# A change to a kernel

A Trainium2 kernel in raw Bass. Each change is traced through the code before it is run; then its result is given, and at the end why.

## The inputs

From the reference program:

~~~python
D_MODEL = 1024
BATCH = 1
SEQ = 512
DEPTH = 1
DEC_BATCH = 1
DEC_SEQ = 512
PAST_LEN = 128
MIX_WIDTH = D_MODEL
MLA_WIDTH = MIX_WIDTH // 2
POOL_WIDTH = MIX_WIDTH - MLA_WIDTH
N_HEADS = 8
QK_NOPE_DIM = 64
QK_ROPE_DIM = 32
QK_HEAD_DIM = QK_NOPE_DIM + QK_ROPE_DIM
V_HEAD_DIM = MLA_WIDTH // N_HEADS
Q_LORA_RANK = D_MODEL // 4
KV_LORA_RANK = D_MODEL // 8
ROPE_THETA = 10000.0
Q_BLOCK = 128
POOL_WINDOWS = (2, 4, 8, 16)
N_POOL_GROUPS = len(POOL_WINDOWS)
POOL_GROUP_DIM = POOL_WIDTH // N_POOL_GROUPS
IN_WIDTH = Q_LORA_RANK + KV_LORA_RANK + QK_ROPE_DIM + POOL_WIDTH
D_FF = 2816
CONV_WIDTH = 3
PLE_DIM = 256
EPS = 1e-6
kernel_name = 'hybrid_mla_pool_encoder'
_drawn_inputs = setup_inputs
def setup_inputs(seed: int = 0) -> dict:
    key = jax.random.key(seed)
    ks = jax.random.split(key, 24)
    f32 = jnp.float32
    def nrm(k, shape, fan_in):
        return jax.random.normal(k, shape, f32) * (fan_in ** -0.5)
    def gain(k, shape):
        return 1.0 + 0.05 * jax.random.normal(k, shape, f32)
    L = DEPTH
    return {
        'x_prompt': jax.random.normal(ks[0], (BATCH, SEQ, D_MODEL), f32),
        'x_sample': jax.random.normal(ks[1], (DEC_BATCH, DEC_SEQ, D_MODEL), f32),
        'p_prompt': jax.random.normal(ks[2], (DEPTH, BATCH, SEQ, PLE_DIM), f32),
        'p_sample': jax.random.normal(ks[3], (DEPTH, DEC_BATCH, DEC_SEQ, PLE_DIM), f32),
        'norm1': gain(ks[4], (L, D_MODEL)),
        'w_in': nrm(ks[5], (L, D_MODEL, IN_WIDTH), D_MODEL),
        'q_a_norm': gain(ks[6], (L, Q_LORA_RANK)),
        'w_q_b': nrm(ks[7], (L, Q_LORA_RANK, N_HEADS, QK_HEAD_DIM), Q_LORA_RANK),
        'kv_a_norm': gain(ks[8], (L, KV_LORA_RANK)),
        'w_kv_b': nrm(ks[9], (L, KV_LORA_RANK, N_HEADS, QK_NOPE_DIM + V_HEAD_DIM), KV_LORA_RANK),
        'pool_w': nrm(ks[10], (L, N_POOL_GROUPS, POOL_GROUP_DIM, POOL_GROUP_DIM), POOL_GROUP_DIM),
        'pool_scale': gain(ks[11], (L, POOL_WIDTH)),
        'w_out': nrm(ks[12], (L, MIX_WIDTH, D_MODEL), MIX_WIDTH),
        'norm2': gain(ks[13], (L, D_MODEL)),
        'w_up': nrm(ks[14], (L, D_MODEL, 2 * D_FF), D_MODEL),
        'conv_w': nrm(ks[15], (L, CONV_WIDTH, 2 * D_FF), CONV_WIDTH),
        'conv_b': 0.02 * jax.random.normal(ks[16], (L, 2 * D_FF), f32),
        'w_down': nrm(ks[17], (L, D_FF, D_MODEL), D_FF),
        'norm3': gain(ks[18], (L, D_MODEL)),
        'w_ple_gate': nrm(ks[19], (L, D_MODEL, D_MODEL), D_MODEL),
        'b_ple_gate': 0.02 * jax.random.normal(ks[20], (L, D_MODEL), f32),
        'w_ple_proj': nrm(ks[21], (L, PLE_DIM, D_MODEL), PLE_DIM),
        'final_norm': gain(ks[22], (D_MODEL,)),
    }
def setup_inputs(seed=0):
    import zlib
    import numpy as np
    out = dict(_drawn_inputs(seed))
    spreads = {}
    factors = {'q_a_norm': 8.0,
     'kv_a_norm': 8.0,
     'conv_b': 18.047,
     'norm3': 200.0,
     'b_ple_gate': 200.0,
     'pool_scale': 8.0,
     'norm2': 6.879,
     'p_prompt': 2.794,
     'p_sample': 2.796,
     'w_ple_gate': 3.976,
     'w_ple_proj': 2.785}
    for name, (base, spread) in spreads.items():
        noise = np.random.default_rng([zlib.crc32(name.encode()), seed]).standard_normal(out[name].shape)
        drawn = base * np.exp(spread * noise) if base else spread * noise
        out[name] = __import__('jax').numpy.asarray(drawn.astype(out[name].dtype))
    for name, factor in factors.items():
        out[name] = (out[name] * factor).astype(out[name].dtype)
    return out
~~~

## The kernel

This version passes the check below. Parts that the changes do not touch are left out, as marked.

~~~python
from contextlib import ExitStack
import numpy as np
import concourse.bass as bass
from concourse import mybir
F32 = mybir.dt.float32
F32R = mybir.dt.float32r
ACT = mybir.ActivationFunctionType
ALU = mybir.AluOpType
AX_X = mybir.AxisListType.X
P = 128
D = 1024
S = 512
NSEQ = 2
KT = D // P
TT = S // P
Q_RANK, KV_RANK, ROPE, NOPE, V_DIM, HEADS = 256, 128, 32, 64, 64, 8
# ... lines 17 to 19 left out
UB = S + 2 * PAD
FF = 2816
# ... lines 22 to 29 left out
T_IN, T_POOL, T_ATT, T_OUT = 0, 8, 9, 17
T_UP = T_OUT + NSEQ * KT
T_DN = T_UP
T_GATE = T_DN + NSEQ * FT
B_X, B_KV, B_Q, B_X2, B_X3 = 0, 2, 4, 6, 8
BANK = {"1": 0, "2": 0, "6": 1, "7": 1, "4": 1, "5": 2, "3": 2}
FRESH = ("1", "6", "5")
# ... lines 37 to 44 stand in the diff
            return ctx.enter_context(nc.sbuf_tensor(name, shape, dt))
        def sem(name):
            return ctx.enter_context(nc.semaphore(name))
        par = sb("par", [P, LINE * -(-NPAR // LINE)])
        XT = sb("XT", [P, NSEQ * KT * S])
        XH = sb("XH", [P, NSEQ, KT, S], F32R)
        XL = sb("XL", [P, NSEQ, KT, S], F32R)
        xt = XT[:, :].rearrange("p (s k t) -> p s k t", s=NSEQ, k=KT)
# ... lines 53 to 56 left out
        WH = sb("WH", [P, 2, KT, P], F32R)
        WL = sb("WL", [P, 2, KT, P], F32R)
# ... lines 59 to 63 left out
        SF = sb("SF", [P, LINE * -(-5124 // LINE)])
        with ExitStack() as tail:
            TL = tail.enter_context(nc.sbuf_tensor("TL", [P, 14 * D], F32))
        GHL = sb("GHL", [P, 2, 2, NSEQ, S], F32R)
        WDHL = sb("WDHL", [P, 2, 2, D], F32R)
# ... lines 69 to 90 left out
        SG = SF[:, 0:2048].rearrange("p (f s t) -> p f s t", f=2, s=NSEQ)
        CV = SF[:, 2048:3072].rearrange("p (s t) -> p s t", s=NSEQ)
        M5C = SF[:, 3072:4096].rearrange("p (f t) -> p f t", f=2)
        E1 = SF[:, 4096:5120].rearrange("p (f t) -> p f t", f=2)
        RAW = [WR, TL[:, 12 * D:14 * D].rearrange("p (a k m) -> p a k m", a=2, k=KT)]
        def quarter(f, r):
            return RAW[f][:, r // 2, 4 * (r % 2):4 * (r % 2) + 4, :]
# ... lines 98 to 113 stand in the diff
        flat_g = GHL[:, :, :, :, :].rearrange("p a c s t -> p a (c s) t")
# ... lines 115 to 121 stand in the diff
        sq3 = [SF[:, 2052:2564], SF[:, 2564:3076]]
        ptok = TL[:, 8 * D:10 * D].rearrange("p (s t d) -> p s t d", s=NSEQ, t=TT)
        PLR = SF[:, 3076:3588].rearrange("p (a k m) -> p a k m", a=2, k=2)
        GZ = SF[:, 3588:4612].rearrange("p (a t) -> p a t", a=2)
        GS = [SF[:, 4612:5124], SF[:, 1540:2052]]
        PLH = WDHL[:, 0].rearrange("p k (a m) -> p a k m", m=P)
        PLL = WDHL[:, 1].rearrange("p k (a m) -> p a k m", m=P)
# ... lines 129 to 131 left out
        ps = [ctx.enter_context(nc.psum_tensor(f"ps{b}", [P, 512], F32)) for b in range(8)]
# ... lines 133 to 148 left out
        w_hi, w_lo, rot_done = sem("w_hi"), sem("w_lo"), sem("rot_done")
# ... lines 150 to 162 left out
        s_ready, max_ready, exp_done, rc_ready, dr_ready = (sem(n) for n in (
# ... lines 164 to 166 left out
        wo_ready, x2_ready, sq_mul, sq_sum = sem("wo_ready"), sem("x2_ready"), sem("sq_mul"), sem("sq_sum")
        sq_zero = sem("sq_zero")
        x2_out = xt_spilled + [sem(f"x2_out{i}") for i in range(2)]
        pt_out = sem("pt_out")
        t_ready, tp_ready, b_hi, b_lo = (sem(n) for n in ("t_ready", "tp_ready", "b_hi", "b_lo"))
        raw_in = [[sem(f"raw_in{f}{r}") for r in range(2)] for f in range(2)]
        ws_ready, uw_hi, uw_lo = sem("ws_ready"), sem("uw_hi"), sem("uw_lo")
        m_done, m_copied, m_summed = sem("m_done"), sem("m_copied"), sem("m_summed")
        tap1, tap0, conv_done, silu_done, g_ready = (sem(n) for n in (
            "tap1", "tap0", "conv_done", "silu_done", "g_ready"))
        cp_ready = sem("cp_ready")
        g_hi, g_lo, dn_tile, dn_ready, dn_free = (sem(n) for n in ("g_hi", "g_lo", "dn_tile", "dn_ready", "dn_free"))
# ... lines 179 to 188 left out
        def mm3(pe, out, wh, wl, xh, xl, first, last, skip=False):
            pe.matmul(out, wh, xh, start=first, stop=False, skip_group_check=skip)
            pe.matmul(out, wh, xl, start=False, stop=False, skip_group_check=skip)
            return pe.matmul(out, wl, xh, start=False, stop=last, skip_group_check=skip)
# ... lines 193 to 200 left out
        def split_kv_lo(dve, n, count):
            dve.wait_ge(w_hi, count + 1)
            for c in range(2):
                hi, lo = (v[:, slot(n), c, :].rearrange("p (h d) -> p h d", h=2) for v in (WH, WL))
                ins = dve.tensor_tensor(lo, WR[:, slot(n), 0:2, c * NOPE:(c + 1) * NOPE], hi.bitcast(F32), ALU.subtract)
            ins.then_inc(w_lo, 1)
        def split_w_hi(act, n, free, count, cols=KT, base=0):
# ... lines 208 to 210 left out
        def split_w_lo(dve, n, count, cols=KT, base=0):
# ... lines 212 to 214 left out
        def windows(eng, g, s, steps):
# ... lines 216 to 221 left out
            cur, lo, hi = u, 0, UB
            for k in range(g + 1):
                left, right = (1, 0) if k == 0 else (1 << (k - 1), 1 << (k - 1))
                lo, hi = lo + left, hi - right
# ... lines 226 to 241 left out
            eng.tensor_tensor(PD[:, s, g, S - PAD:S], e1, u[:, S:S + PAD], ALU.subtract).then_inc(diff_ready[s], 1)
# ... lines 243 to 247 left out
        def _(sp):
# ... lines 249 to 259 left out
            def load_in(n):
                sp.wait_ge(w_lo, n - 1)
# ... lines 262 to 273 left out
            sp.wait_ge(w_lo, T_POOL - 1)
            sp.dma_start(WR[:, slot(T_POOL), 4:8, :], w["pool_w"].rearrange("g c d -> c g d")).then_inc(poolw_in, 16)
            with sp.Fori(0, HEADS // 2) as i:
                sp.wait_ge(w_lo, i * 2 + (T_ATT - 1))
# ... lines 278 to 280 left out
                sp.wait_ge(w_lo, i * 2 + T_ATT)
                sp.dma_start(WR[:, slot(T_ATT + 1), 0:2, :], w["w_kv_b"][:, bass.ds(i * 2, 2), :]).then_inc(wkv_in, 16)
            def load_out(n):
                m = (n - T_OUT) % KT
                sp.wait_ge(w_lo, n - 1)
                sp.dma_start(WR[:, slot(n), :, :], wtile(w["w_out"][:, m * P:(m + 1) * P])).then_inc(ring_in[slot(n)], 16)
# ... lines 287 to 292 stand in the diff
                sp.dma_start(xt_dram[:, cols], XT[:, cols]).then_inc(x2_out[piece], 16)
            for n in range(T_OUT, T_OUT + 4):
                load_out(n)
            sp.wait_ge(q_proj, 2 * HEADS)
            sp.wait_ge(k_proj, HEADS)
            sp.wait_ge(v_proj, HEADS)
            sp.dma_start(ptok[:, 0], p_in[0].rearrange("(t p) d -> p t d", p=P)).then_inc(p_in_sem, 16)
            sp.dma_start(ptok[:, 1], p_in[1].rearrange("(t p) d -> p t d", p=P)).then_inc(p_in_sem, 16)
            for q in range(4):
                if q % 2 == 0:
                    sp.wait_ge(o_ready, HEADS - 1 + q // 2)
# ... lines 304 to 310 stand in the diff
            for n in range(T_OUT + KT + 2, T_OUT + KT + 4):
                load_out(n)
            store_x2(0, 0, 0, KT)
# ... lines 314 to 338 stand in the diff
            for q in range(4):
                sp.dma_start(XT[:, q * 2048:(q + 1) * 2048], xt_dram[:, q * 2048:(q + 1) * 2048]).then_inc(xt_back[q], 16)
            def up_block(i, f, more=True):
                base = 7 * f
                if more:
                    sp.wait_ge(uw_lo, i * 14 + (base + UP_COUNT["7"]))
                    load_raw(i + 1, f, 0)
                    load_raw(i + 1, f, 2)
                    sp.wait_ge(uw_lo, i * 14 + (base + UP_COUNT["3"]))
# ... lines 348 to 352 left out
                if more:
                    sp.wait_ge(uw_lo, i * 14 + (base + UP_COUNT["4"]))
# ... lines 355 to 358 left out
            def load_down(s, k, c, first=False):
                j = s * FT + c
                if not first:
                    sp.wait_ge(w_lo, k + (T_DN + j - 1))
# ... lines 363 to 371 left out
            sp.wait_ge(uw_lo, last * 14 + 7)
            load_down(0, 0, 0, first=True)
            load_down(0, 0, 1, first=True)
            sp.wait_ge(m_summed, 3 * FT - 2)
# ... lines 376 to 384 left out
            sp.wait_ge(pt_out, 16)
# ... lines 386 to 421 left out
        def _(pe):
# ... lines 423 to 499 left out
            def project_k(i, s, free, count):
# ... lines 501 to 503 left out
                bank = 0 if i or s else 1
# ... lines 505 to 507 left out
            def values(i, s):
                bank = 7 if i else 4 + s
# ... lines 510 to 629 left out
            def out_tile(s, i, c, fresh=False, first=False):
                n = T_OUT + s * KT + c
                pe.wait_ge(w_lo, i * 4 + (n + 1))
                if not fresh:
                    pe.wait_ge(x2_ready, i * 4 + (s * KT + c - 3))
                for e, k in enumerate([4, 5, 6, 7, 0, 1, 2, 3]):
                    if first and k == 0:
                        weigh(HEADS // 2 - 1, 1, range(TT))
                    if first and k == 3:
                        pe.wait_ge(o_lo, HEADS - 1)
                    ins = mm3(pe, ps[c][:, :], WH[:, slot(n), k, :], WL[:, slot(n), k, :],
                              XH[:, s, k, :], XL[:, s, k, :], e == 0, e == KT - 1)
                ins.then_inc(wo_ready, 1)
# ... lines 643 to 648 left out
            pe.wait_ge(qf_ready, 2 * HEADS)
            for m in range(KT):
                out_tile(0, m // 4, m % 4, fresh=m < 4, first=m == 0)
                if m == 1:
                    pe.wait_ge(pt_ready, 8 * HEADS)
                    turn_p(0)
                if m == 2:
                    pe.wait_ge(o_norm, HEADS)
                    pe.wait_ge(rr_copied, HEADS)
                    turn_p(1)
            pe.wait_ge(o_lo, HEADS)
# ... lines 660 to 667 left out
            def product(kind, f, k_slot, ks=range(4), fresh=False):
                hi, lo = MOVE[kind]
                wh, wl = up_w(WH, k_slot), up_w(WL, k_slot)
                for k in ks:
                    if fresh:
                        pe.wait_ge(b_lo, PIECE[kind] + k + 1)
                    ins = mm3(pe, ps[4 * f + BANK[kind]][:, :], wh[:, k, :], wl[:, k, :], hi[:, k, :], lo[:, k, :],
# ... lines 675 to 690 stand in the diff
                    pe.wait_ge(uw_lo, i * 14 + (base + UP_COUNT[kind]))
                    if kind == "1":
                        pe.wait_ge(conv_done, i * 8 + (before + 1))
                    if kind == "6":
                        pe.wait_ge(conv_done, i * 8 + (before + 4))
                    if kind == "5":
                        pe.wait_ge(conv_done, i * 8 + (before + 3))
                    if kind == "2":
                        pe.wait_ge(m_copied, copy_at(0, i, f, True))
                    if kind == "7":
                        pe.wait_ge(m_summed, sum_at(1, i, f, True))
                    if kind == "4":
                        pe.wait_ge(m_summed, sum_at(2, i, f, True))
                    product(kind, f, UP_SLOT[kind])
            def down(s, q, c, first=False, last=False):
                j = s * FT + c
                pe.wait_ge(w_lo, q + (T_DN + j + 1))
                pe.wait_ge(g_lo, q + (j + 1))
                for m in range(KT):
                    if first and s:
                        pe.wait_ge(dn_free, m + 1)
                    elif first and m in (0, 4, 5):
                        pe.wait_ge(conv_done, {0: 4 * FT - 4, 4: 4 * FT - 1, 5: 4 * FT}[m])
                    ins = mm3(pe, ps[m][:, :], WH[:, slot(T_DN + j), m, :], WL[:, slot(T_DN + j), m, :],
                              GH[:, slot(j), :], GL[:, slot(j), :], first, last)
                    if last:
# ... lines 717 to 736 stand in the diff
            for s in range(NSEQ):
                down(s, 0, 0, first=True)
                down(s, 0, 1)
# ... lines 740 to 744 left out
            def gate(k):
                s, m = divmod(k, KT)
                n, c = T_GATE + k, k % 2
                pe.wait_ge(w_lo, n + 1)
                if k >= 2:
                    pe.wait_ge(gz_ready, k - 1)
                else:
                    pe.wait_ge(dn_free, KT + c + 1)
                for a in range(KT):
                    if m == 0:
                        pe.wait_ge(b_lo, 28 + s * KT + a + 1)
                    ins = mm3(pe, ps[c][:, :], WH[:, slot(n), a, :], WL[:, slot(n), a, :],
                              XH[:, s, a, :], XL[:, s, a, :], a == 0, a == KT - 1)
                ins.then_inc(gate_ready, 1)
                pe.wait_ge(pl_lo, k + 1)
                if k >= 2:
                    pe.wait_ge(gp_ready, k - 1)
                else:
                    pe.wait_ge(dn_free, KT + 4 + c + 1)
                for a in range(2):
                    ins = mm3(pe, ps[4 + c][:, :], PLH[:, c, a, :], PLL[:, c, a, :],
# ... lines 766 to 804 left out
        def _(act):
# ... lines 806 to 871 left out
            def k_split(i, s):
# ... lines 873 to 875 left out
                bank = 0 if i or s else 1
# ... lines 877 to 962 left out
            def diff_hi(q):
                g, s = 3 - q // 2, q % 2
                act.wait_ge(diff_ready[s], 4 - g)
                act.activation(XH[:, s, 4 + g, :], PD[:, s, g, :], ACT.Copy).then_inc(d_hi, 1)
# ... lines 967 to 996 left out
            def ring_hi(n, more, free, count):
                act.wait_ge(ring_in[slot(n)], more * 8 + 16 * ((n - T_OUT) // 2 + 1))
                split_w_hi(act, n, free, count)
            def piece_hi(out, raw, free, count):
                act.wait_ge(free, count)
                act.activation(out, raw, ACT.Copy).then_inc(b_hi, 1)
            def up_hi(raw, free, count, slot_free, slot_count, k_slot):
                act.wait_ge(free, count)
                act.wait_ge(slot_free, slot_count)
                act.activation(up_w(WH, k_slot), raw, ACT.Copy).then_inc(uw_hi, 1)
            for m in range(KT):
                ring_hi(T_OUT + m + 2, 0, wo_ready, m + 1)
                if m == 3:
                    for a in range(4):
                        act.wait_ge(p_tr_ready, a + 1)
# ... lines 1012 to 1023 stand in the diff
            up_hi(quarter(1, 1), raw_in[1][1], 32, wo_ready, 2 * KT, 3)
            def copy_m1(i, f, steady=True):
# ... lines 1026 to 1037 stand in the diff
                act.activation(out, ps[4 * f + bank][:, :], ACT.Identity, scale=taps_of(1, val, f), bias=taps_of(3, val, f)).then_inc(tap1, 1)
            def gate0(i, f, steady=True):
                act.wait_ge(cp_ready, i + 1)
                act.wait_ge(m_done, done_at("2", i, f, steady))
# ... lines 1042 to 1098 stand in the diff
            val0(0, 1, False)
            silu(0, 1, 1)
            def up_block(i, f, more=True):
                n, raws = i + f, 4 * (1 - f)
                copy_m1(i, f)
                up_hi(quarter(f, 2), ws_ready, i * 8 + (4 * f + 3), m_done, i * 14 + up_at("1", f), UP_SLOT["7"])
                up_hi(quarter(f, 1), ws_ready, i * 8 + (4 * f + 4), m_done, i * 14 + up_at("6", f), UP_SLOT["3"])
# ... lines 1106 to 1125 left out
            def g_split(q, j):
                act.wait_ge(g_in[slot(j)], q * 8 + 16 * (j // 2 + 1))
                act.activation(GH[:, slot(j), :], GR[:, slot(j), :], ACT.Copy).then_inc(g_hi, 1)
# ... lines 1129 to 1143 left out
            def x3_hi_of(k):
                s, m = divmod(k, KT)
                act.wait_ge(dn_free, k + 1)
                act.activation(XH[:, s, m, :], xt[:, s, m, :], ACT.Copy,
                               scale=par[:, N3 + m:N3 + m + 1]).then_inc(b_hi, 1)
# ... lines 1149 to 1220 left out
        def _(dve):
            def f32(v):
                return v.bitcast(F32)
# ... lines 1224 to 1353 left out
            def k_low(i, s):
                bank = 0 if i or s else 1
# ... lines 1356 to 1456 left out
            def add_out(s, m):
                dve.wait_ge(wo_ready, s * KT + m + 1)
                dve.tensor_tensor(xt[:, s, m, :], xt[:, s, m, :], ps[m % 4][:, :], ALU.add).then_inc(x2_ready, 1)
            def norm_x2(s, m):
                dve.wait_ge(rb_ready, B_X2 + s + 1)
                piece = s * (1 + m // 4 + m // 7)
                dve.wait_ge(x2_out[piece], 16 if piece > 1 else 32)
                dve.scalar_tensor_tensor(xt[:, s, m, :], xt[:, s, m, :], par[:, N2 + m:N2 + m + 1], ps[4 + s][:, :],
                                         ALU.mult, ALU.mult).then_inc(t_ready, 1)
            def piece_lo(kind, k, raw):
                dve.wait_ge(b_hi, PIECE[kind] + k + 1)
                hi, lo = MOVE[kind]
                dve.tensor_tensor(lo[:, k, :], raw, f32(hi[:, k, :]), ALU.subtract).then_inc(b_lo, 1)
            def up_lo(raw, k_slot, count):
                dve.wait_ge(uw_hi, count)
                dve.tensor_tensor(up_w(WL, k_slot), raw, f32(up_w(WH, k_slot)), ALU.subtract).then_inc(uw_lo, 1)
# ... lines 1473 to 1477 left out
            for m in range(KT):
                add_out(0, m)
                split_w_lo(dve, T_OUT + m + 2, T_OUT + m + 2)
            for h in range(2):
                dve.wait_ge(xt_back[2 + h], 16)
            for m in range(KT):
                add_out(1, m)
                if m < KT - 2:
                    split_w_lo(dve, T_OUT + KT + m + 2, T_OUT + KT + m + 2)
# ... lines 1487 to 1536 stand in the diff
                val, bank = c % 2, (0, 3, 2, 1)[c]
                out = (SG[:, f, 0], CV[:, 1], SG[:, f, 1], CV[:, 0])[c]
                dve.wait_ge(tap1, i * 8 + (4 * f + c + 1))
                dve.scalar_tensor_tensor(out[:, 1:S], ps[4 * f + bank][:, 0:S - 1], taps_of(0, val, f), out[:, 1:S],
                                         ALU.mult, ALU.add).then_inc(tap0, 1)
            def tap_right(i, f, c):
                val, bank = c % 2, (0, 3, 2, 1)[c]
                out = (SG[:, f, 0], CV[:, 1], SG[:, f, 1], CV[:, 0])[c]
                dve.wait_ge(tap0, i * 8 + (4 * f + c + 1))
                dve.scalar_tensor_tensor(out[:, 0:S - 1], ps[4 * f + bank][:, 1:S], taps_of(2, val, f), out[:, 0:S - 1],
                                         ALU.mult, ALU.add).then_inc(conv_done, 1)
            def product(i, f, s):
# ... lines 1549 to 1580 stand in the diff
            tap_right(0, 0, 1)
            tap_left(0, 0, 2)
            up_lo(quarter(0, 1), 3, 15)
            tap_right(0, 0, 2)
            tap_left(0, 0, 3)
            up_lo(quarter(0, 0), 0, 16)
# ... lines 1587 to 1629 left out
            def g_low(q, j):
                dve.wait_ge(g_hi, q + (j + 1))
                dve.tensor_tensor(GL[:, slot(j), :], GR[:, slot(j), :], f32(GH[:, slot(j), :]), ALU.subtract).then_inc(g_lo, 1)
# ... lines 1633 to 1654 left out
            def add_down(k):
                s, m = divmod(k, KT)
                dve.wait_ge(dn_ready, k + 1)
                if m % 4 == 0:
                    dve.wait_ge(xt_back[2 * s + m // 4], 32)
                dve.tensor_tensor(xt[:, s, m, :], xt[:, s, m, :], ps[m][:, :], ALU.add).then_inc(dn_free, 1)
            def x3_low(k):
                s, m = divmod(k, KT)
                dve.wait_ge(b_hi, 28 + k + 1)
                dve.scalar_tensor_tensor(XL[:, s, m, :], xt[:, s, m, :], par[:, N3 + m:N3 + m + 1], f32(XH[:, s, m, :]),
                                         ALU.mult, ALU.subtract).then_inc(b_lo, 1)
            def p_low(s):
                for k in range(2):
                    dve.wait_ge(p_hi, 4 + 2 * s + k + 1)
                    dve.tensor_tensor(PL[:, k, s, :], PTR[:, 2 * s + k, :], f32(PH[:, k, s, :]), ALU.subtract).then_inc(p_lo, 1)
# ... lines 1670 to 1693 left out
            def ple_low(k):
                dve.wait_ge(pl_hi, k + 1)
                dve.tensor_tensor(PLL[:, k % 2], PLR[:, k % 2], f32(PLH[:, k % 2]), ALU.subtract).then_inc(pl_lo, 1)
            def gate(k):
# ... lines 1698 to 1709 left out
                dve.tensor_tensor(xt[:, s, m, :], xt[:, s, m, :], GS[c], ALU.add).then_inc(x4_ready, 1)
# ... lines 1711 to 1754 left out
        def _(pool):
# ... lines 1756 to 1799 left out
            def add_turned(n):
                pool.wait_ge(q_step, n + 1)
                pool.wait_ge(qf_ready, n + 1)
                pool.tensor_tensor(QF[NOPE:HEAD, n % 2, :], QF[NOPE:HEAD, n % 2, :], QTMP[NOPE:HEAD, :],
                                   ALU.add).then_inc(q_rot, 1)
# ... lines 1805 to 1835 left out
            def squares(s, m, ready, count, done):
                pool.wait_ge(ready, count)
                pool.tensor_tensor(SQT, xt[:, s, bass.ds(m, 1), :], xt[:, s, bass.ds(m, 1), :], ALU.mult).then_inc(sq_mul, 1)
                pool.wait_ge(sq_mul, done)
                pool.tensor_tensor(SQ[:, s, :], SQ[:, s, :], SQT, ALU.add).then_inc(sq_sum, 1)
                pool.wait_ge(sq_sum, done)
            pool.wait_ge(p_tr, 8 * HEADS)
            pool.memset(SQ[:, :, :], 0.0).then_inc(sq_zero, 1)
            pool.wait_ge(sq_zero, 1)
            def place_taps(i, first=False):
                if not first:
# ... lines 1847 to 1854 stand in the diff
            root(B_X2, 4, 4)
# ... lines 1856 to 1877 stand in the diff
                    pool.wait_ge(raw_in[f][r], i * 32 + 32)
                pool.wait_ge(uw_lo, i * 14 + (wide - 8))
                combine(s1_buf(f), quarter(f, 2), quarter(f, 3), ALU.add, n + (base + 1))
                pool.wait_ge(uw_lo, i * 14 + (wide - 4))
                combine(S2, s1_buf(f), quarter(f, 0), ALU.subtract, n + (base + 2))
                combine(quarter(f, 2), quarter(f, 0), quarter(f, 2), ALU.subtract, n + (base + 3))
                pool.wait_ge(uw_lo, i * 14 + (wide + 1))
# ... lines 1885 to 1893 left out
            pool.wait_ge(g_ready, 4 * NPAIR)
            pool.memset(SQ[:, :, :], 0.0).then_inc(sq_zero, 1)
            pool.wait_ge(sq_zero, 2)
            for k in range(NSEQ * KT):
                s = k // KT
                pool.wait_ge(x3_sq, k + 1)
                pool.tensor_tensor(SQ[:, s, :], SQ[:, s, :], sq3[k % 2], ALU.add).then_inc(sq_sum, 1)
# ... lines 1901 to 1938 left out
~~~

## The check

Each version is built for the chip and then run in the instruction-level simulator with its race detector on. The run must end, and the outputs must be finite and agree with the reference within bounds. A version can fail by a data race, a semaphore race, a deadlock, NaN or inf, wrong values, a read of memory that it has not written, or a refusal by the build. The simulator fills memory that was never written with NaN and refuses most reads of bytes that still belong to an earlier tile.

## Change 1, to the kernel above

~~~diff
--- before.py
+++ after.py
@@ -37,8 +37,9 @@
 STEADY = ("1", "6", "5", "2", "7", "3", "4")
 UP_SLOT = {"1": 0, "6": 1, "5": 2, "2": 3, "7": 0, "3": 1, "4": 2}
 UP_COUNT = {"2": 1, "1": 2, "6": 3, "5": 4, "7": 5, "3": 6, "4": 7}
-ENTRY = ("1", "2", "5", "6", "7", "3", "4")
-PIECE = {"1": 0, "2": 4, "5": 8, "6": 12, "7": 16, "3": 20, "4": 24}
+ENTRY = ("1", "5", "6", "2", "7", "3", "4")
+PIECE = {"1": 0, "2": 4, "b": 8, "3": 12, "5": 16, "6": 20, "7": 24, "4": 28}
+WHOLE_DONE = (1, 2, 4, 8)
 def encoder(nc, x, p_in, w, y, consts):
     with ExitStack() as ctx:
         def sb(name, shape, dt=F32):
@@ -98,16 +99,16 @@
         def s1_buf(f):
             return (RB[:, :], R[:, 1, :])[f].rearrange("p (k m) -> p k m", k=4)
         S2 = R[:, 0, :].rearrange("p (k m) -> p k m", k=4)
-        def entry_at(kind, f):
-            return 2 * ENTRY.index(kind) + f + 1
+        def entry_at(kind):
+            return 3 if kind == "1" else 8 + ENTRY.index(kind)
         def up_at(kind, f):
             return 7 * f + STEADY.index(kind) + 1
         def done_at(kind, i, f, steady):
-            return i * 14 + up_at(kind, f) if steady else entry_at(kind, f)
+            return i * 14 + up_at(kind, f) if steady else entry_at(kind)
         def copy_at(k, i, f, steady):
-            return i * 4 + (2 * f + k + 1) if steady else 2 * k + f + 1
+            return i * 4 + (2 * f + k + 1) if steady else 2 * k + 2
         def sum_at(k, i, f, steady):
-            return i * 6 + (3 * f + k + 1) if steady else 2 * k + f + 1
+            return i * 6 + (3 * f + k + 1) if steady else 2 * k + 2
         def up_w(v, k):
             return v[:, 1 - k // 2, 4 * (k % 2):4 * (k % 2) + 4, :]
         flat_c = CHL[:, :, :, :, :].rearrange("p a c s t -> p (a c s t)")[:, 0:4096].rearrange("p (a k t) -> p a k t", a=2, k=4)
@@ -115,7 +116,10 @@
         flat_w = WDHL[:, :, :, :].rearrange("p a c t -> p a (c t)").rearrange("p a (k t) -> p a k t", k=4)
         MOVE = {"1": (XH[:, 0, 0:4], XL[:, 0, 0:4]), "2": (XH[:, 0, 4:8], XL[:, 0, 4:8]),
                 "5": (XH[:, 1, 0:4], XL[:, 1, 0:4]), "3": (XH[:, 1, 4:8], XL[:, 1, 4:8]),
+                "b": (flat_c[:, 0], flat_c[:, 1]),
                 "6": (flat_g[:, 0], flat_g[:, 1]), "7": (flat_w[:, 0], flat_w[:, 1]), "4": (flat_c[:, 0], flat_c[:, 1])}
+        RAWE = TL[:, 0:2 * D].rearrange("p (a k m) -> p a k m", a=2, k=KT)
+        EWH, EWL = (WDHL[:, a].rearrange("p v (k m) -> p v k m", k=KT) for a in range(2))
         PTS = TL[:, 10 * D:12 * D].rearrange("p (a t) -> p a t", a=4)
         PTR = SF[:, 2048:4096].rearrange("p (a t) -> p a t", a=4)
         GH, GL = GHL[:, 0, :, 0, :], GHL[:, 1, :, 0, :]
@@ -287,6 +291,9 @@
             def load_raw(i, f, r):
                 cols = bass.ds(i * 2 * P + (f * P + (r // 2) * FF), P)
                 sp.dma_start(quarter(f, r), w["w_up"][4 * P * (r % 2):4 * P * (r % 2 + 1), cols].rearrange("(k p) m -> p k m", p=P)).then_inc(raw_in[f][r % 2], 16)
+            def load_first(r):
+                sp.dma_start(RAWE[:, r // 2, 4 * (r % 2):4 * (r % 2) + 4, :], w["w_up"][4 * P * (r % 2):4 * P * (r % 2 + 1), (r // 2) * FF:(r // 2) * FF + P].rearrange(
+                    "(k p) m -> p k m", p=P)).then_inc(raw_in[0][r % 2], 16)
             def store_x2(piece, s, a, b):
                 cols = slice((s * KT + a) * S, (s * KT + b) * S)
                 sp.wait_ge(x2_ready, s * KT + b)
@@ -304,7 +311,12 @@
                 sp.dma_start(XT[:, q * 2048:(q + 1) * 2048], xt_dram[:, q * 2048:(q + 1) * 2048]).then_inc(xt_back[q], 16)
             for r in range(4):
                 load_raw(0, 1, r)
-            for n in range(T_OUT + 4, T_OUT + KT + 2):
+            for n in range(T_OUT + 4, T_OUT + 6):
+                load_out(n)
+            sp.wait_ge(s_ready, 8 * HEADS)
+            for r in range(4):
+                load_first(r)
+            for n in range(T_OUT + 6, T_OUT + KT + 2):
                 load_out(n)
             sp.wait_ge(p_hi, 4)
             sp.dma_start(pt_dram, TL[:, 10 * D:12 * D]).then_inc(pt_out, 16)
@@ -314,25 +326,20 @@
             for n in range(T_OUT + KT + 4, T_OUT + 2 * KT):
                 load_out(n)
             store_x2(1, 1, 0, 4)
-            sp.wait_ge(w_lo, T_UP - 1)
-            load_raw(0, 0, 2)
-            load_raw(0, 0, 3)
-            sp.wait_ge(w_lo, T_UP)
-            load_raw(0, 0, 0)
-            load_raw(0, 0, 1)
             store_x2(2, 1, 4, 7)
             store_x2(3, 1, 7, 8)
+            sp.wait_ge(uw_lo, 7)
+            sp.wait_ge(w_lo, T_UP)
+            for r in (1, 0, 2, 3):
+                load_raw(1, 0, r)
             def store_g(i, f):
                 sp.wait_ge(g_ready, i * 4 + (2 * f + 2))
                 sp.dma_start(g_dram[:, bass.ds(i * 4 * S + f * 2 * S, 2 * S)],
                              SG[:, f].rearrange("p s t -> p (s t)")).then_inc(g_out[f], 16)
-            sp.wait_ge(ws_ready, 6)
-            for r, f, count in ((0, 0, 1), (0, 1, 8), (2, 0, 9), (2, 1, 10), (1, 0, 11), (1, 1, 12), (3, 0, 13), (3, 1, 14)):
+            for r, count in ((0, 10), (2, 12), (1, 13), (3, 14)):
                 sp.wait_ge(uw_lo, count)
-                if count == 8:
-                    sp.wait_ge(ws_ready, 8)
-                load_raw(1, f, r)
-            sp.wait_ge(b_lo, 28)
+                load_raw(1, 1, r)
+            sp.wait_ge(b_lo, 32)
             store_g(0, 0)
             for piece in range(4):
                 sp.wait_ge(x2_out[piece], 16 if piece > 1 else 32)
@@ -675,16 +682,26 @@
                               kind in FRESH and k == 0, k == 3, skip=True)
                 if ks[-1] == 3:
                     ins.then_inc(m_done, 1)
-            def entry(kind, f, ks=range(4)):
-                idx = 2 * ENTRY.index(kind) + f
-                pe.wait_ge(uw_lo, idx + 1)
+            def whole(c, ks=range(KT)):
+                s, val = divmod(c, 2)
+                pe.wait_ge(uw_lo, 7 if val else 3)
+                pe.wait_ge(x2_ready, KT + c + 5)
+                for k in ks:
+                    pe.wait_ge(b_lo, KT * s + k + 1)
+                    hi, lo = (XH[:, s, k, :], XL[:, s, k, :]) if s == 0 or k >= 4 else (v[:, k, :] for v in MOVE["b"])
+                    ins = mm3(pe, ps[c][:, :], EWH[:, val, k, :], EWL[:, val, k, :], hi, lo, k == 0, k == KT - 1)
+                if ks[-1] == KT - 1:
+                    ins.then_inc(m_done, 4 if c == 3 else 1)
+            def entry(kind):
+                idx = ENTRY.index(kind)
+                pe.wait_ge(uw_lo, 8 + idx)
                 if kind == "2":
-                    pe.wait_ge(m_copied, copy_at(0, 0, f, False))
+                    pe.wait_ge(m_copied, copy_at(0, 0, 1, False))
                 if kind in ("7", "3"):
-                    pe.wait_ge(m_summed, sum_at(1, 0, f, False))
+                    pe.wait_ge(m_summed, sum_at(1, 0, 1, False))
                 if kind == "4":
-                    pe.wait_ge(m_summed, sum_at(2, 0, f, False))
-                product(kind, f, idx % 4, ks, fresh=f == 0)
+                    pe.wait_ge(m_summed, sum_at(2, 0, 1, False))
+                product(kind, 1, idx % 4, fresh=True)
             def up(i, f):
                 base, before = 7 * f, 4 * f - 8
                 for kind in STEADY:
@@ -717,20 +734,22 @@
                         ins.then_inc(dn_ready, 1)
                 if not last:
                     ins.then_inc(dn_tile, 1)
-            entry("1", 0, range(0, 2))
+            whole(0, range(0, 2))
             pe.wait_ge(sq_sum, 2 * KT - 1)
             pe.wait_ge(x_sq, 2 * TT + 1)
             for t in range(TT):
                 pe.matmul(ps[6][:, TT + t:TT + t + 1], SQ[:, 1, t * P:(t + 1) * P], ones[:, 0:1], start=True, stop=False)
                 ins = pe.matmul(ps[6][:, TT + t:TT + t + 1], SQT[:, t * P:(t + 1) * P], ones[:, 0:1], start=False, stop=True)
             ins.then_inc(ss_ready, 1)
-            entry("1", 0, range(2, 4))
-            entry("1", 1, range(0, 2))
+            whole(0, range(2, KT))
+            whole(1, range(0, 3))
             spread(B_X2 + 1, 5)
-            entry("1", 1, range(2, 4))
+            whole(1, range(3, KT))
+            entry("1")
+            whole(2)
+            whole(3)
             for kind in ENTRY[1:]:
-                for f in range(2):
-                    entry(kind, f)
+                entry(kind)
             with pe.Fori(1, NPAIR) as i:
                 up(i, 0)
                 up(i, 1)
@@ -1012,12 +1031,16 @@
                         act.activation(PTS[:, a, :], ps[4 + a][:, :], ACT.Copy).then_inc(p_hi, 1)
             for m in range(KT - 2):
                 ring_hi(T_OUT + KT + m + 2, 0, wo_ready, KT + m + 1)
+                if m < 2:
+                    for r in range(2):
+                        act.wait_ge(raw_in[0][r], 32)
+                    act.activation(EWH[:, m], RAWE[:, m], ACT.Copy).then_inc(uw_hi, 3 + m)
                 if m >= 2:
                     for k in range(2 * m - 4, 2 * m - 2):
                         piece_hi(XH[:, 0, k, :], xt[:, 0, k, :], t_ready, k + 1)
-            up_hi(quarter(0, 0), raw_in[0][0], 32, wo_ready, 2 * KT - 1, 0)
-            up_hi(quarter(1, 0), raw_in[1][0], 32, wo_ready, 2 * KT - 1, 1)
-            up_hi(quarter(0, 1), raw_in[0][1], 32, wo_ready, 2 * KT, 2)
+            up_hi(quarter(1, 0), raw_in[1][0], 32, wo_ready, 2 * KT - 1, 0)
+            up_hi(s1_buf(1), ws_ready, 2, wo_ready, 2 * KT - 1, 1)
+            up_hi(S2, ws_ready, 6, wo_ready, 2 * KT, 2)
             act.wait_ge(x2_ready, 2 * KT)
             act.wait_ge(sq_sum, 2 * KT - 1)
             act.activation(SQT, xt[:, 1, KT - 1, :], ACT.Square).then_inc(x_sq, 1)
@@ -1026,12 +1049,12 @@
                 act.wait_ge(m_done, done_at("1", i, f, steady))
                 if steady:
                     act.wait_ge(m_summed, i * 6 + (3 * f - 3))
-                act.activation(E1[:, f, :], ps[4 * f][:, :], ACT.Copy).then_inc(m_copied, 1)
+                act.activation(E1[:, f, :], ps[4 * f][:, :], ACT.Copy).then_inc(m_copied, 1 if steady else 2)
             def copy_m5(i, f, steady=True):
                 act.wait_ge(m_done, done_at("5", i, f, steady))
                 if steady:
                     act.wait_ge(m_summed, i * 6 + (3 * f - 3))
-                act.activation(M5C[:, f, :], ps[4 * f + 2][:, :], ACT.Copy).then_inc(m_copied, 1)
+                act.activation(M5C[:, f, :], ps[4 * f + 2][:, :], ACT.Copy).then_inc(m_copied, 1 if steady else 2)
             def taps_of(q, val, f):
                 return col[:, CP + 2 * (2 * q + val) + f:CP + 2 * (2 * q + val) + f + 1]
             def centre(out, bank, val, f):
@@ -1042,57 +1065,51 @@
                 if steady:
                     act.wait_ge(g_out[f], i * 16)
                 centre(SG[:, f, 0, :], 0, 0, f)
-            def val1(i, f, steady=True, first=False):
+            def val1(i, f, steady=True):
                 act.wait_ge(m_summed, sum_at(2, i, f, steady))
-                if not first:
-                    act.wait_ge(g_ready, i * 4 + (2 * f - 1))
+                act.wait_ge(g_ready, i * 4 + (2 * f - 1))
                 centre(CV[:, 1, :], 3, 1, f)
             def gate1(i, f, steady=True):
                 act.wait_ge(m_done, done_at("3", i, f, steady))
                 centre(SG[:, f, 1, :], 2, 0, f)
-            def val0(i, f, steady=True, first=False):
+            def val0(i, f, steady=True):
                 act.wait_ge(m_done, done_at("4", i, f, steady))
-                if not first:
-                    act.wait_ge(g_ready, i * 4 + 2 * f)
+                act.wait_ge(g_ready, i * 4 + 2 * f)
                 centre(CV[:, 0, :], 1, 1, f)
             def silu(i, f, s):
                 act.wait_ge(conv_done, i * 8 + (4 * f + 2 * s + 1))
                 act.activation(SG[:, f, s, :], SG[:, f, s, :], ACT.Silu).then_inc(silu_done, 1)
-            copy_m1(0, 0, False)
-            up_hi(s1_buf(0), ws_ready, 3, m_done, entry_at("1", 0), 0)
+            def whole_centre(c):
+                out = (SG[:, 0, 0, :], CV[:, 1, :], SG[:, 0, 1, :], CV[:, 0, :])[c]
+                bank, val = (0, 3, 2, 1)[c], c % 2
+                act.wait_ge(m_done, WHOLE_DONE[bank])
+                centre(out, bank, val, 0)
+            for k in range(KT):
+                piece_hi((MOVE["b"][0][:, k, :] if k < 4 else XH[:, 1, k, :]), xt[:, 1, k, :], t_ready, KT + k + 1)
             for k in range(4):
-                piece_hi(XH[:, 1, k, :], xt[:, 0, k, :], t_ready, KT + 2 * k + 2)
+                piece_hi(XH[:, 1, k, :], xt[:, 0, k, :], t_ready, 2 * KT + k + 1)
             copy_m1(0, 1, False)
-            up_hi(s1_buf(1), ws_ready, 1, m_done, entry_at("1", 1), 1)
-            up_hi(S2, ws_ready, 4, m_done, entry_at("2", 0), 2)
+            up_hi(quarter(1, 2), ws_ready, 4, m_done, entry_at("1"), 0)
             for k in range(4):
-                piece_hi(MOVE["6"][0][:, k, :], xt[:, 0, k, :], t_ready, 2 * KT + 2 * k + 2)
-            up_hi(quarter(1, 0), ws_ready, 6, m_done, entry_at("2", 1), 3)
-            copy_m5(0, 0, False)
-            up_hi(quarter(0, 2), ws_ready, 5, m_done, entry_at("5", 0), 0)
+                piece_hi(MOVE["6"][0][:, k, :], xt[:, 0, k, :], t_ready, 2 * KT + 4 + k + 1)
+            act.wait_ge(cp_ready, 1)
+            whole_centre(0)
+            copy_m5(0, 1, False)
+            up_hi(s1_buf(0), ws_ready, 8, m_done, entry_at("5"), 1)
             for k in range(4):
                 piece_hi(MOVE["7"][0][:, k, :], xt[:, 1, k, :], tp_ready, k + 1)
-            copy_m5(0, 1, False)
-            up_hi(quarter(1, 2), ws_ready, 2, m_done, entry_at("5", 1), 1)
-            for k in range(4):
-                piece_hi(XH[:, 1, 4 + k, :], xt[:, 1, 4 + k, :], t_ready, 2 * KT + 2 * k + 1)
-            up_hi(quarter(0, 1), ws_ready, 7, m_done, entry_at("6", 0), 2)
-            up_hi(quarter(1, 1), ws_ready, 8, m_done, entry_at("6", 1), 3)
+            up_hi(quarter(1, 3), raw_in[1][1], 32, m_done, entry_at("6"), 2)
             for k in range(4):
                 piece_hi(MOVE["4"][0][:, k, :], xt[:, 0, 4 + k, :], tp_ready, 4 + k + 1)
-            up_hi(quarter(0, 3), raw_in[0][1], 32, m_done, entry_at("7", 0), 0)
-            up_hi(quarter(1, 3), raw_in[1][1], 32, m_done, entry_at("7", 1), 1)
-            gate0(0, 0, False)
-            val1(0, 0, False, first=True)
-            gate1(0, 0, False)
+            up_hi(quarter(0, 1), raw_in[0][1], 64, m_done, entry_at("2"), 3)
+            up_hi(quarter(0, 0), raw_in[0][0], 64, m_done, entry_at("7"), 0)
+            for c in range(1, 4):
+                whole_centre(c)
             silu(0, 0, 0)
-            up_hi(quarter(0, 1), raw_in[0][1], 64, m_done, entry_at("3", 1), 3)
-            val0(0, 0, False, first=True)
-            up_hi(quarter(0, 0), raw_in[0][0], 64, m_done, entry_at("4", 0), 0)
+            up_hi(S2, ws_ready, 10, m_done, entry_at("3"), 1)
             silu(0, 0, 1)
             gate0(0, 1, False)
-            up_hi(S2, ws_ready, 10, m_done, entry_at("4", 1), 1)
-            up_hi(s1_buf(0), ws_ready, 9, m_done, entry_at("3", 0), 2)
+            up_hi(s1_buf(0), ws_ready, 9, m_done, entry_at("4"), 2)
             val1(0, 1, False)
             gate1(0, 1, False)
             silu(0, 1, 0)
@@ -1487,50 +1504,69 @@
                 if m == 0:
                     norm2(0)
                     diagonal(B_X2, 4)
+                if m < 2:
+                    dve.wait_ge(uw_hi, 3 + 4 * m)
+                    dve.tensor_tensor(EWL[:, m], RAWE[:, m], f32(EWH[:, m]), ALU.subtract).then_inc(uw_lo, 3 + m)
                 if 2 <= m < 6:
                     for k in range(2 * m - 4, 2 * m - 2):
                         norm_x2(0, k)
                     for k in range(2 * m - 4, 2 * m - 2):
                         piece_lo("12"[k // 4], k % 4, xt[:, 0, k, :])
                 if m == 6:
-                    up_lo(quarter(0, 0), 0, 1)
-                    up_lo(quarter(1, 0), 1, 2)
-            up_lo(quarter(0, 1), 2, 3)
+                    up_lo(quarter(1, 0), 0, 8)
+                    up_lo(s1_buf(1), 1, 9)
+            up_lo(S2, 2, 10)
             norm2(1)
-            up_lo(quarter(1, 1), 3, 4)
+            up_lo(quarter(1, 1), 3, 11)
             diagonal(B_X2 + 1, 5)
-            up_lo(s1_buf(0), 0, 5)
-            for k in range(4):
-                norm_x2(1, k)
-                dve.wait_ge(t_ready, KT + 2 * k + 1)
+            def low_x2(m):
+                if m == 0:
+                    dve.wait_ge(pt_out, 16)
+                piece_lo("b3"[m // 4], m % 4, xt[:, 1, m, :])
+            def sum_t1(k):
+                dve.wait_ge(t_ready, KT + k + 1)
+                dve.wait_ge(b_lo, PIECE["1"] + k + 1)
                 dve.tensor_tensor(xt[:, 0, k, :], xt[:, 1, k, :], xt[:, 0, k, :], ALU.subtract).then_inc(t_ready, 1)
-                if k:
-                    piece_lo("5", k - 1, xt[:, 0, k - 1, :])
-            piece_lo("5", 3, xt[:, 0, 3, :])
-            up_lo(s1_buf(1), 1, 6)
-            up_lo(S2, 2, 7)
-            for k in range(4):
-                norm_x2(1, 4 + k)
-                dve.wait_ge(t_ready, 2 * KT + 2 * k + 1)
+            def sum_t2(k):
+                dve.wait_ge(t_ready, 2 * KT + k + 1)
                 dve.wait_ge(b_lo, PIECE["5"] + k + 1)
                 dve.tensor_tensor(xt[:, 0, k, :], xt[:, 1, 4 + k, :], xt[:, 0, k, :], ALU.subtract).then_inc(t_ready, 1)
-                if k:
-                    piece_lo("6", k - 1, xt[:, 0, k - 1, :])
-            piece_lo("6", 3, xt[:, 0, 3, :])
-            up_lo(quarter(1, 0), 3, 8)
+            def sum_t3(k):
+                dve.wait_ge(b_lo, PIECE["b"] + k + 1)
+                dve.tensor_tensor(xt[:, 1, k, :], xt[:, 1, 4 + k, :], xt[:, 1, k, :], ALU.subtract).then_inc(tp_ready, 1)
+            def sum_t4(k):
+                dve.wait_ge(t_ready, 2 * KT + 4 + k + 1)
+                dve.wait_ge(b_lo, PIECE["2"] + k + 1)
+                dve.tensor_tensor(xt[:, 0, 4 + k, :], xt[:, 0, 4 + k, :], xt[:, 0, k, :], ALU.subtract).then_inc(tp_ready, 1)
+            for m in range(KT):
+                norm_x2(1, m)
+                if m >= 2:
+                    low_x2(m - 2)
+            for k in range(4):
+                sum_t1(k)
+                if k < 2:
+                    low_x2(6 + k)
+                else:
+                    piece_lo("5", k - 2, xt[:, 0, k - 2, :])
+            for k in range(4):
+                sum_t2(k)
+                if k < 2:
+                    piece_lo("5", 2 + k, xt[:, 0, 2 + k, :])
+                else:
+                    piece_lo("6", k - 2, xt[:, 0, k - 2, :])
             def add_u2(i, f, steady=True):
                 dve.wait_ge(m_done, done_at("6", i, f, steady))
                 dve.wait_ge(m_copied, copy_at(0, i, f, steady))
-                dve.tensor_tensor(ps[4 * f + 1][:, :], ps[4 * f + 1][:, :], E1[:, f, :], ALU.add).then_inc(m_summed, 1)
+                dve.tensor_tensor(ps[4 * f + 1][:, :], ps[4 * f + 1][:, :], E1[:, f, :], ALU.add).then_inc(m_summed, 1 if steady else 2)
             def add_v(i, f, steady=True):
                 dve.wait_ge(m_copied, copy_at(1, i, f, steady))
                 dve.wait_ge(m_summed, sum_at(0, i, f, steady))
-                dve.tensor_tensor(ps[4 * f + 2][:, :], ps[4 * f + 1][:, :], M5C[:, f, :], ALU.add).then_inc(m_summed, 1)
+                dve.tensor_tensor(ps[4 * f + 2][:, :], ps[4 * f + 1][:, :], M5C[:, f, :], ALU.add).then_inc(m_summed, 1 if steady else 2)
             def add_c22(i, f, steady=True):
                 dve.wait_ge(m_done, done_at("7", i, f, steady))
                 if steady:
                     dve.wait_ge(conv_done, i * 8 + (4 * f - 6))
-                dve.tensor_tensor(ps[4 * f + 3][:, :], ps[4 * f + 1][:, :], M5C[:, f, :], ALU.add).then_inc(m_summed, 1)
+                dve.tensor_tensor(ps[4 * f + 3][:, :], ps[4 * f + 1][:, :], M5C[:, f, :], ALU.add).then_inc(m_summed, 1 if steady else 2)
             def taps_of(q, val, f):
                 return col[:, CP + 2 * (2 * q + val) + f:CP + 2 * (2 * q + val) + f + 1]
             def tap_left(i, f, c):
@@ -1549,32 +1585,28 @@
                 dve.wait_ge(silu_done, i * 4 + (2 * f + s + 1))
                 dve.wait_ge(conv_done, i * 8 + (4 * f + (4, 2)[s]))
                 dve.tensor_tensor(SG[:, f, s, :], SG[:, f, s, :], CV[:, s, :], ALU.mult).then_inc(g_ready, 1)
-            up_lo(quarter(0, 2), 0, 9)
             for k in range(4):
-                dve.wait_ge(t_ready, 2 * KT + 2 * k + 1)
-                dve.tensor_tensor(xt[:, 1, k, :], xt[:, 1, 4 + k, :], xt[:, 1, k, :], ALU.subtract).then_inc(tp_ready, 1)
-            add_u2(0, 0, False)
+                sum_t3(k)
+                if k < 2:
+                    piece_lo("6", 2 + k, xt[:, 0, 2 + k, :])
+                else:
+                    if k == 2:
+                        up_lo(quarter(1, 2), 0, 12)
+                    piece_lo("7", k - 2, xt[:, 1, k - 2, :])
+            add_u2(0, 1, False)
             for k in range(4):
-                piece_lo("7", k, xt[:, 1, k, :])
-            up_lo(quarter(1, 2), 1, 10)
-            add_u2(0, 1, False)
-            add_v(0, 0, False)
-            add_v(0, 1, False)
-            for k in range(4):
-                dve.wait_ge(t_ready, 2 * KT + 2 * k + 2)
-                dve.wait_ge(b_lo, PIECE["2"] + k + 1)
-                dve.tensor_tensor(xt[:, 0, 4 + k, :], xt[:, 0, 4 + k, :], xt[:, 0, k, :], ALU.subtract).then_inc(tp_ready, 1)
-            for k in range(4):
-                piece_lo("3", k, xt[:, 1, 4 + k, :])
-            up_lo(quarter(0, 1), 2, 11)
-            up_lo(quarter(1, 1), 3, 12)
-            add_c22(0, 0, False)
+                sum_t4(k)
+                if k == 1:
+                    add_v(0, 1, False)
+                    up_lo(s1_buf(0), 1, 13)
+                if k < 2:
+                    piece_lo("7", 2 + k, xt[:, 1, 2 + k, :])
+                else:
+                    piece_lo("4", k - 2, xt[:, 0, 2 + k, :])
             add_c22(0, 1, False)
-            dve.wait_ge(pt_out, 16)
-            for k in range(4):
+            up_lo(quarter(1, 3), 2, 14)
+            for k in range(2, 4):
                 piece_lo("4", k, xt[:, 0, 4 + k, :])
-            up_lo(quarter(0, 3), 0, 13)
-            up_lo(quarter(1, 3), 1, 14)
             tap_left(0, 0, 0)
             tap_right(0, 0, 0)
             tap_left(0, 0, 1)
@@ -1847,8 +1879,8 @@
                     pool.wait_ge(conv_done, i * 8)
                 pool.tensor_copy(col[:, CP:CP + 16].rearrange("p (k f) -> p k f", f=2),
                                  par[:, 0:N1].rearrange("p (k f) -> p k f", f=FT)[:, :, bass.ds(i * 2, 2)]).then_inc(cp_ready, 1)
-            def combine(out, a, b, op, count):
-                pool.tensor_tensor(out, a, b, op).then_inc(ws_ready, 1)
+            def combine(out, a, b, op, count, step=1):
+                pool.tensor_tensor(out, a, b, op).then_inc(ws_ready, step)
                 pool.wait_ge(ws_ready, count)
             with pool.Fori(0, KT) as m:
                 squares(0, m, x2_ready, m + 1, m + 1)
@@ -1856,22 +1888,14 @@
             place_taps(0, first=True)
             for r in range(2):
                 pool.wait_ge(raw_in[1][r], 32)
-            combine(s1_buf(1), quarter(1, 2), quarter(1, 3), ALU.add, 1)
-            combine(quarter(1, 2), quarter(1, 0), quarter(1, 2), ALU.subtract, 2)
+            combine(s1_buf(1), quarter(1, 2), quarter(1, 3), ALU.add, 2, step=2)
+            combine(quarter(1, 2), quarter(1, 0), quarter(1, 2), ALU.subtract, 4, step=2)
+            combine(S2, s1_buf(1), quarter(1, 0), ALU.subtract, 6, step=2)
+            combine(s1_buf(0), quarter(1, 1), S2, ALU.subtract, 8, step=2)
             with pool.Fori(0, KT - 1) as m:
                 squares(1, m, x2_ready, m + (KT + 1), m + (KT + 1))
-            for r in range(2):
-                pool.wait_ge(raw_in[0][r], 32)
-            combine(s1_buf(0), quarter(0, 2), quarter(0, 3), ALU.add, 3)
-            combine(S2, s1_buf(0), quarter(0, 0), ALU.subtract, 4)
-            combine(quarter(0, 2), quarter(0, 0), quarter(0, 2), ALU.subtract, 5)
             root(B_X2 + 1, 4, 5)
-            pool.wait_ge(uw_lo, 2)
-            combine(quarter(1, 0), s1_buf(1), quarter(1, 0), ALU.subtract, 6)
-            pool.wait_ge(uw_lo, 3)
-            combine(quarter(0, 1), quarter(0, 1), S2, ALU.subtract, 7)
-            pool.wait_ge(uw_lo, 4)
-            combine(quarter(1, 1), quarter(1, 1), quarter(1, 0), ALU.subtract, 8)
+            pool.wait_ge(uw_lo, 13)
             def up_sums(i, f):
                 n, base, wide = i * 8, 4 * f, 7 * f
                 for r in range(2):
~~~

### Trace

1. The hunks in order.
 - Constants: ENTRY is reordered, PIECE gains "b" and now ends with "4" at 28, and WHOLE_DONE is new.
 - Count functions: entry_at, copy_at and sum_at are renumbered for f=1 only.
 - Views: MOVE["b"] on flat_c, RAWE on TL[0:2D], EWH/EWL on WDHL.
 - SP: load_first is added, the raw reloads are rearranged, and `b_lo, 28` becomes 32.
 - PE: whole(c) on ps[0..3], with entry now f=1 only on ps[4..7].
 - ACT: splits EWH and takes a new piece order and whole_centre.
 - DVE: EWL, low_x2, sum_t1 to sum_t4, and a new up_lo order.
 - Pool: combine gains step=2, and a wait on uw_lo 13 is added.

2. Does uw_lo keep its total of 14? EWL adds 3 and 4, giving 7. Then up_lo runs 8 for quarter(1,0), 9 for s1_buf(1), 10 for S2, 11 for quarter(1,1), 12 for quarter(1,2), 13 for s1_buf(0) and 14 for quarter(1,3). `pe.wait_ge(uw_lo, 8 + idx)` asks for 8 to 14 in the order 1,5,6,2,7,3,4. The slots `idx % 4` are 0,1,2,3,0,1,2, the same as the up_hi and up_lo slots. uw_hi goes 3, 7, then 8 and up; DVE waits for 3 and 7. The counts agree.

3. m_done on PE: whole(0) 1, whole(1) 2, entry("1") 3, whole(2) 4, whole(3) 8, then 9 to 14. entry_at gives 3 for "1" and 9 to 14 for the rest. WHOLE_DONE by bank is 1,2,4,8. whole_centre c=1 reads bank 3, which is sequence 1, value half, and goes to CV[:, 1]; c=3 reads bank 1 into CV[:, 0]. Both match divmod(c, 2).

4. m_copied steps by two to 4, and m_summed by two to 6. copy_at and sum_at give 2k+2. The steady bases i*4, i*6 and i*14 hold at i=1.

5. Is ps[c] free for whole(c)? `pe.wait_ge(x2_ready, KT + c + 5)` is 13 for c=0, which is add_out(1, 4), the last reader of bank 0; for c=3 it is 16. ps[4] and ps[5] hold the spread values. entry("1") follows whole(0), which needs b_lo 8, so every norm_x2(0) is done. entry("6") follows whole(3), which needs b_lo 16. These banks are ordered.

6. Does MOVE["7"] overwrite EWH too soon? Both are WDHL. ACT writes it after `copy_m5(0, 1, False)`, which waits for m_done 9, past whole(3) at 8. MOVE["4"] reuses the bytes of "b" after `m_done, entry_at("6")` = 10. Both are closed by those waits.

7. RAWE is in TL, whose stack closes before GHL and WDHL are allocated, so the bytes are probably shared. SP waits for `s_ready, 8 * HEADS` before load_first; what lived in TL[0:2D] is in lines left out. If GHL shares them, the write of MOVE["6"] comes after ACT has seen m_done 3, and entry("1") needs uw_lo 8, past EWL's reads. low_x2(0) takes over the wait on pt_out for flat_c's low half.

8. Raw reloads. load_raw(1, 0, r) waits for uw_lo 7 and w_lo T_UP, so WR is free; raw_in[0] goes 32 to 64, and ACT asks for 64. quarter(1,0) is reloaded at 10, where S2's low part shows that Pool's ws_ready 6 was reached. quarter(1,1) goes at 13, after ws_ready 8. quarter(1,3) goes at 14. No reader is overtaken.

9. Pool: up_sums(1, 0) would write s1_buf(0) after uw_lo 6, but s1_buf(0) now has its low split at 13. `pool.wait_ge(uw_lo, 13)` covers this. The S2 write waits for 14-4 = 10, which is S2's own count.

10. The order for a cycle: ACT emits "b", "3", "5", copy_m1, "6", copy_m5, "7", "4". DVE's lows follow in that order. m_done 9 needs b_lo 20 and uw_lo 9, and all "5" lows precede DVE's wait for "7". add_u2 needs m_done 10, hence b_lo 24, and piece_lo("6", 3) stands before it. No cycle shows.

11. Now the piece totals. Old PIECE ended at 24+4 = 28, so b_hi and b_lo were 28 on leaving the entry. New piece_hi calls: 8 for sequence 0, 8 for sequence 1, and 4 each for "5", "6", "7", "4". The total is 32, and DVE's piece_lo also reaches 32. SP's wait was moved to `sp.wait_ge(b_lo, 32)`. Who else counts from 28?

12. x3_low still has `dve.wait_ge(b_hi, 28 + k + 1)`, and no hunk touches it. At k=0 it asks for 29, while b_hi is already 32 before the down projection. ACT's x3_hi_of(0) waits `act.wait_ge(dn_free, k + 1)`, writes XH[:, 0, 0, :] and only then lifts b_hi to 33. So DVE, after its own add_down(0), may read `f32(XH[:, s, m, :])` while ACT is writing or before it starts. At k=1, 2 and 3 the waits are 30, 31 and 32, all already met. At k=7 the wait of 36 proves only x3_hi_of(3). At k=15 the wait of 44 proves only x3_hi_of(11). Every k is four short.

13. PE's gate is the same. `pe.wait_ge(b_lo, 28 + s * KT + a + 1)` at s=0, a=0 asks for 29 against 32. At a=7 it asks for 36, proving only x3_low(3). XH and XL of later tiles are then not ordered by this wait. The left-out DVE and ACT sequences around these calls cannot be read, but the printed wait is the one that ties x3_low(k) to x3_hi_of(k).

14. Could a reset save it? The passing code used 28 as the total of b_hi and b_lo without one, and the changed SP line expects 32 on the same counter. A reset would also break the offset of 28. Nothing printed closes the question.

15. Weighing: the renumbering inside the entry holds, and no deadlock or refusal was found. The stale base of 28 in x3_low and gate leaves DVE's read of XH unordered with ACT's write, and PE's wait on `b_lo` for XL four tiles short. Wrong values could follow from the stale operands, but the unordered pair is what the race detector should meet first. The forecast is a data race on XH at x3_low.

Verdict before the run: it fails with a data race (chance of passing: 4 in 100).

### Result

The version failed with a data race.

~~~text
RaceCondition: Single-core race (core 0)
READ(XH) without proper synchronization with prior op WRITE(XH) which is Activation instruction #695, but this READ is only synchronized with Activation instructions through #694.
Prior Instruction I-5232 : ACT Activation wait:S[dn_free]>=1 out=[dt.float32r@XH_set:[[8192, 128], [1, 512]]] in=[dt.float32@XT_set:[[8192, 128], [1, 512]], 0, dt.float32@par_set+192:[[224, 128], [1, 1]], 0] func=ActivationFunctionType.Copy  update:S[b_hi]++1
Current Instruction I-6862 : DVE TensorScalarPtr wait:S[b_hi]>=29 out=[dt.float32r@XL_set:[[8192, 128], [1, 512]]] in=[dt.float32@XT_set:[[8192, 128], [1, 512]], dt.float32@par_set+192:[[224, 128], [1, 1]], dt.float32@XH_set:[[8192, 128], [1, 512]]] op0=AluOpType.mult reverse0=False op1=AluOpType.subtract reverse1=False apply_transpose=False is_tensor_scalar_addr=False is_scalar_tensor_tensor=True is_tensor_tensor_scan=False negate_second_output=False  update:S[b_lo]++1
~~~

## Trying a fix

Step 12 found it: the message's `wait:S[b_hi]>=29` is `x3_low(0)`, met by the entry's 32 before the Activation write that waits for `dn_free` 1 lifts `b_hi` to 33. Step 13 names the same slip in `gate` on `b_lo`. Both bases have to become 32.

~~~diff
--- before.py
+++ after.py
@@ -772,5 +772,5 @@
                 for a in range(KT):
                     if m == 0:
-                        pe.wait_ge(b_lo, 28 + s * KT + a + 1)
+                        pe.wait_ge(b_lo, 32 + s * KT + a + 1)
                     ins = mm3(pe, ps[c][:, :], WH[:, slot(n), a, :], WL[:, slot(n), a, :],
                               XH[:, s, a, :], XL[:, s, a, :], a == 0, a == KT - 1)
@@ -1693,5 +1693,5 @@
             def x3_low(k):
                 s, m = divmod(k, KT)
-                dve.wait_ge(b_hi, 28 + k + 1)
+                dve.wait_ge(b_hi, 32 + k + 1)
                 dve.scalar_tensor_tensor(XL[:, s, m, :], xt[:, s, m, :], par[:, N3 + m:N3 + m + 1], f32(XH[:, s, m, :]),
                                          ALU.mult, ALU.subtract).then_inc(b_lo, 1)
~~~

With base 32, `x3_low(k)` waits for the increment of `x3_hi_of(k)`, and `gate` waits for `x3_low` of the tile it reads. The totals end at 48 on both counters, so neither wait exceeds what is produced. The remaining risk is a left-out line that still counts from 28, or a second race later in the tail which the first stop hid. The entry itself ran through to the down projection, which favours a pass. Chance of passing: 77 in 100.

The patched version passed the check.

The pass confirms that the race on `XH` is gone and that no later fault stopped the run; the patched version was not run on a chip. The patch cures the fault: `x3_low(k)` now counts the increment of its own `x3_hi_of(k)`, and it gives up no part of the change. The hunk in `gate` follows from the same arithmetic, but no run tested it alone. That the calls of `x3_hi_of` and `x3_low` go up in `k` rests on lines left out.

## Why change 1 failed

The deciding rule comes from the code: a wait on a shared counter, where nothing else orders the read after the write, has to reach the producer's own increment, above everything that earlier phases leave there. Before the change the entry left 28, so each wait met its own tile.

On a chip. A chip would be exposed too: the Trainium skill's architecture page says the engines run in parallel and synchronize only through semaphores, and DVE could subtract a stale high part.

The trace in hindsight. The forecast was right, in both the kind of failure and the place. Steps 11 and 12 decided it, and they hold.

Step 13 carried the recount to `gate`; the patched version has `32 + s * KT + a + 1` there. The runs settle step 14's doubt about a reset: the unordered read shows that the entry's total was still on the counter, and the patched version ends with waits that count on from 32.

Step 7 left the earlier contents of `TL[0:2D]` to lines left out and called the sharing with GHL only probable. The patched version leaves those lines as they were and meets no complaint there in the simulator. Step 13 also noted the unseen calls around `x3_low` and `x3_hi_of`; with the new bases they raise no complaint either. Step 1 is wrong to give `entry` the banks `ps[4..7]`: with `ps[4 * f + BANK[kind]]` it writes only `ps[4]` to `ps[6]`, and `ps[7]` is written by `add_c22` on DVE; the forecast does not rest on this.

To carry over. When a change alters how many increments a shared semaphore receives in one phase, recount the base in every later wait on that semaphore, including waits in functions that no hunk touches.
